# A change to a kernel

A Trainium2 kernel in raw Bass. Each change is traced through the code before it is run; then its result is given, and at the end why.

## The inputs

From the reference program:

~~~python
D_MODEL = 1024
BATCH = 1
SEQ = 256
DEPTH = 2
GRID_W = 64
CTX_LEN = 256
N_MIXERS = 4
Q_BLOCK = 128
CHUNK = 64
ROPE_THETA = 10000.0
NORM_EPS = 1e-6
N_MOD = 9
D_FF = 2816
DIFF_HEADS = 8
DIFF_HEAD_DIM = D_MODEL // DIFF_HEADS // 2
RET_HEADS = 4
RET_KEY_DIM = D_MODEL // RET_HEADS
RET_VAL_DIM = 2 * D_MODEL // RET_HEADS
HGRN_EXPAND = 128
HGRN_HEADS = D_MODEL // HGRN_EXPAND
HGRN_KEY_DIM = HGRN_EXPAND
HGRN_VAL_DIM = D_MODEL // HGRN_HEADS
GQA_HEAD_DIM = 128
GQA_Q_HEADS = D_MODEL // GQA_HEAD_DIM
GQA_KV_HEADS = 2
GQA_GROUP = GQA_Q_HEADS // GQA_KV_HEADS
kernel_name = "hybrid_interleaved_diffusion_trunk"
_drawn_inputs = setup_inputs
def setup_inputs(seed: int = 0) -> dict:
    key = jax.random.key(seed)
    ks = jax.random.split(key, 32)
    D, F = D_MODEL, D_FF
    cnt = [len(range(m, DEPTH, N_MIXERS)) for m in range(N_MIXERS)]
    nA, nB, nC, nD = cnt
    def nrm(i, shape, scale):
        return jax.random.normal(ks[i], shape, jnp.float32) * scale
    gqa_in = D + 2 * GQA_KV_HEADS * GQA_HEAD_DIM
    return {
        "x": nrm(0, (BATCH, SEQ, D), 1.0),
        "c": nrm(1, (BATCH, D), 1.0),
        "ctx": nrm(2, (BATCH, CTX_LEN, D), 1.0),
        "c_ctx": nrm(3, (D,), 1.0),
        "mod_w": nrm(4, (DEPTH, D, N_MOD * D), 0.5 * D ** -0.5),
        "mod_b": nrm(5, (DEPTH, N_MOD * D), 0.02),
        "ffn1_w13": nrm(6, (DEPTH, D, 2 * F), D ** -0.5),
        "ffn1_w2": nrm(7, (DEPTH, F, D), F ** -0.5),
        "ffn2_w13": nrm(8, (DEPTH, D, 2 * F), D ** -0.5),
        "ffn2_w2": nrm(9, (DEPTH, F, D), F ** -0.5),
        "diff_w_in": nrm(10, (nA, D, 3 * D), D ** -0.5),
        "diff_w_out": nrm(11, (nA, D, D), D ** -0.5),
        "diff_lambda": nrm(12, (nA, 4, DIFF_HEAD_DIM), 0.1),
        "diff_subln_g": 1.0 + nrm(13, (nA, 2 * DIFF_HEAD_DIM), 0.02),
        "ret_w_in": nrm(14, (nB, D, 6 * D), D ** -0.5),
        "ret_w_out": nrm(15, (nB, 2 * D, D), (2 * D) ** -0.5),
        "ret_decay_exp": 5.0 + jnp.arange(RET_HEADS, dtype=jnp.float32) + nrm(16, (nB, 2, RET_HEADS), 0.1),
        "hgrn_w_in": nrm(17, (nC, D, 5 * D), D ** -0.5),
        "hgrn_w_out": nrm(18, (nC, D, D), D ** -0.5),
        "hgrn_lb_logits": nrm(19, (DEPTH, D), 0.1),
        "hgrn_norm_g": 1.0 + nrm(20, (nC, HGRN_VAL_DIM), 0.02),
        "gqa_w_in": nrm(21, (nD, D, gqa_in), D ** -0.5),
        "gqa_w_out": nrm(22, (nD, D, D), D ** -0.5),
        "gqa_q_norm_g": 1.0 + nrm(23, (nD, GQA_HEAD_DIM), 0.02),
        "gqa_k_norm_g": 1.0 + nrm(24, (nD, GQA_HEAD_DIM), 0.02),
        "final_norm_g": 1.0 + nrm(25, (D,), 0.02),
    }
def setup_inputs(seed=0):
    import zlib
    import numpy as np
    out = dict(_drawn_inputs(seed))
    spreads = {}
    factors = {'diff_lambda': 3.766, 'diff_subln_g': 8.0, 'final_norm_g': 2.808}
    for name, (base, spread) in spreads.items():
        noise = np.random.default_rng([zlib.crc32(name.encode()), seed]).standard_normal(out[name].shape)
        drawn = base * np.exp(spread * noise) if base else spread * noise
        out[name] = __import__('jax').numpy.asarray(drawn.astype(out[name].dtype))
    for name, factor in factors.items():
        out[name] = (out[name] * factor).astype(out[name].dtype)
    return out
~~~

## The kernel

This version passes the check below. Parts that the changes do not touch are left out, as marked.

~~~python
from contextlib import ExitStack
import concourse.bass as bass
from concourse import mybir
import numpy as np
ALU = mybir.AluOpType
ACT = mybir.ActivationFunctionType
AX = mybir.AxisListType
F32 = mybir.dt.float32
F32R = mybir.dt.float32r
P = 128
D = 1024
DT = D // P
LAT = 256
CTX = 256
TOK = LAT + CTX
# ... lines 16 to 23 left out
GRID_W = 64
# ... lines 25 to 28 left out
DH = 8
DD = 64
LAM_INIT = 0.8 - 0.6 * float(np.exp(np.float64(0.0)))
V = 4 * DH
AT_SUM, AT_SPREAD = 9, 11
AT_SQUARE, AT_HI, AT_LO = 7, 12, 13
V_STEPS = 4 * (DH - 1) + AT_HI + 1
RH = 4
RK = 256
# ... lines 38 to 47 left out
def rope_rows(n_tokens, head_dim):
    nq = head_dim // 4
    t = np.arange(n_tokens, dtype=np.float32)
    row, col = np.floor(t / GRID_W).astype(np.float32), np.mod(t, GRID_W).astype(np.float32)
    inv = np.float32(THETA) ** (-np.arange(nq, dtype=np.float32) * np.float32(2.0) / np.float32(head_dim // 2))
    cos, sin = [], []
    for pos in (row, col):
        ang = (inv[:, None] * pos[None, :]).astype(np.float32)
# ... lines 56 to 74 stand in the diff
def plan():
    phases = []
    at = dict(q=0, sa=0, sb=0, n=0, x=0, u=0, xh=0, nm=0, st=0, sq=0, fold=0, half=0, xp=0, unit=START_UNITS)
    def add(kind, q=0, s=0, sa=0, sb=0, n=0, x=0, u=0, **kw):
# ... lines 79 to 81 left out
        if kind == "norm":
            parts = kw["T"] // LAT
            made = (dict(x=DT, xh=2 * DT, nm=DT, st=1, sq=DT) if at["n"] == 0 else
                    dict(xp=parts * DT // 2, xh=parts * DT, nm=parts * DT, st=parts, sq=POOLED + 2 * parts, fold=3 * parts - 2,
                         half=parts - 1))
# ... lines 87 to 91 left out
    for L in range(DEPTH):
# ... lines 93 to 97 left out
        if L == 0:
            add("diff_qk", q=4, s=4, units=3)
            add("diff_v", q=2, s=2)
            add("diff_attn", x=DH)
# ... lines 102 to 115 left out
    for before, ph in zip(phases, phases[1:]):
# ... lines 117 to 122 left out
def row(t, i):
    if isinstance(i, int):
        return t[:, i, :]
    return t[:, bass.ds(i, 1), :].rearrange("p a b -> p (a b)")
def trunk(nc, tokens, columns, cond_rows, row_params, mod_start, mod_rows, f1_w13, f1_w2, f2_w13, f2_w2,
          diff_w_in, diff_w_out, ret_w_in, ret_w_out, consts, out):
# ... lines 129 to 132 left out
    with ExitStack() as stack:
        def sb(name, shape, dt=F32, where=stack):
            return where.enter_context(nc.sbuf_tensor(name, shape, dt))
        def sem(name):
            return stack.enter_context(nc.semaphore(name))
# ... lines 138 to 144 left out
        tmp = sb("tmp", [P, 5, TOK])
        keep = sb("keep", [P, C_KEEP])
        ones = sb("ones", [P, P])
        modT = sb("modT", [P, DEPTH * MODT, 2])
        cols_in = sb("cols_in", [P, COLUMNS])
        modb = cols_in[:, 0:DEPTH * MODT]
        gcols = cols_in[:, DEPTH * MODT:DEPTH * MODT + DT + 1]
        cond_in = cols_in[:, DEPTH * MODT + DT + 1:]
        cond = sb("cond", [P, DT, 2])
# ... lines 154 to 160 stand in the diff
        later, earlier, twice = (modw[:, n * 2 * LAT:(n + 1) * 2 * LAT].rearrange("p (k t) -> p k t", k=2)
                                 for n in range(3))
        ex_odd = modw[:].rearrange("p (b j t) -> p b j t", b=2, j=2)
# ... lines 164 to 166 left out
        with ExitStack() as g:
            oh = sb("oh", [P, 2 * D // P, LAT], F32R, where=g)
            ol = sb("ol", [P, 2 * D // P, LAT], F32R, where=g)
        extra_hi, extra_lo = (flat(uh[:, a:a + 4, :]).rearrange("p (k c) -> p k c", c=CW) for a in (4, 8))
        region = sb("region", [P, 2 * FT * TOK])
        taken = [0]
        def part(*shape, at=None):
            a = taken[0] if at is None else at
            n = int(np.prod(shape))
            taken[0] = a + n
            assert taken[0] <= 2 * FT * TOK
            names = "abcd"[:len(shape)]
            flat = region[:, a:a + n]
            if len(shape) == 1:
                return flat
            return flat.rearrange(f"p ({' '.join(names)}) -> p {' '.join(names)}",
                                  **{k: v for k, v in zip(names[1:], shape[1:])})
        rows_in = part(4 * DD + 2 * RH, at=0)
        lamr = rows_in[:, 0:4 * DD].rearrange("p (a d) -> p a d", a=4)
        decr = rows_in[:, 4 * DD:]
        lamp = part(2, DD)
        start_w = {tile: (part(DT, P) if tile in START_MADE else part(D))
# ... lines 189 to 191 left out
        cond_one = region[0:1, start_end - 2 * D:start_end]
        def start_junk(d):
            a = start_end - 2 * (DT - d + 1) * D if d > 1 else start_end + 4 * TOK
            return region[:, a:a + D], region[:, a + D:a + 2 * D]
        qk = part(2 * DH, TOK, at=0)
        vd = part(TT, D)
# ... lines 198 to 200 left out
        droped = part(2, LAT)
        qr = part(DT, LAT, at=0)
        kr = part(DT, TOK)
# ... lines 204 to 207 left out
        rroped = part(2, 2, LAT, at=taken[0] - 4 * LAT)
# ... lines 209 to 222 left out
        pt = stack.enter_context(nc.psum_tensor("pt", [P, 8, TOK], F32))
        SUM, BC = 7, 6
# ... lines 225 to 253 left out
        rope_landed, swapped, rope_terms, roped = (sem("rope_landed"), sem("swapped"), sem("rope_terms"),
                                                   sem("roped"))
# ... lines 256 to 259 left out
        pv_done, o_copied, o_squared, o_summed = sem("pv_done"), sem("o_copied"), sem("o_squared"), sem("o_summed")
        hvar_ready, hrstd_ready, hbcast_ready = sem("hvar_ready"), sem("hrstd_ready"), sem("hbcast_ready")
        o_scaled, o_hi = sem("o_scaled"), sem("o_hi")
        g_step, g_act, expo_ready = sem("g_step"), sem("g_act"), sem("expo_ready")
# ... lines 264 to 269 stand in the diff
        w13 = {1: f1_w13, 2: f2_w13}
        w2 = {1: f1_w2, 2: f2_w2}
        junk = [flat(pt[:, 4:6, :]), flat(pt[:, 6:8, :])]
        def units_of(L, group):
# ... lines 274 to 301 left out
        def start_out(tile):
            return pt[:, (SUM, 4, 5)[START_MADE.index(tile) % 3], 0:2]
# ... lines 304 to 313 left out
        def _(sp):
# ... lines 315 to 341 left out
            sp.dma_start(keep[:], consts[:, 0:C_KEEP]).then_inc(keep_landed, 16)
# ... lines 343 to 351 left out
            for ph in phases:
# ... lines 353 to 366 left out
                elif kind in ("diff_qk", "diff_v", "ret_q", "ret_k", "ret_v", "ret_gate"):
                    w, col0, count = {"diff_qk": (diff_w_in, 0, 4), "diff_v": (diff_w_in, 2 * D, 2),
# ... lines 369 to 372 left out
                    if kind == "diff_v":
                        sp.wait_ge(x_even, ph["xp"])
                        sp.dma_start(droped, consts[:, C_DROPE:C_RROPE].rearrange("p (a t) -> p a t", a=2)).then_inc(rope_landed, 16)
                    if kind == "ret_v":
                        sp.wait_ge(x_even, ph["xp"])
                        sp.dma_start(rroped, consts[:, C_RROPE:C_ALL].rearrange("p (a b t) -> p a b t", a=2, b=2)).then_inc(rope_landed, 16)
# ... lines 379 to 391 left out
        def _(pool):
            nc.gpsimd.memset(ones[:], 1.0).then_inc(ones_ready, 1)
# ... lines 394 to 401 left out
            def add(ph, e, T):
# ... lines 403 to 405 left out
                nc.gpsimd.tensor_tensor(ssq[:, 0:T], ssq[:, 0:T], tmp[:, e % 2, 0:T], ALU.add).then_inc(sq_added, 1)
# ... lines 407 to 453 left out
        def _(act):
# ... lines 455 to 469 left out
            def square(d, cut):
                nc.scalar.activation(tmp[:, d % 2, cut], hT[:, d, cut], ACT.Square).then_inc(sq_ready, 1)
# ... lines 472 to 477 left out
            def copy_out(ph, dst, T, i, s):
                for t in range(2):
                    tile_done((ph["sa"], ph["sb"])[s] + i, s, t, 2 * (ph["q"] + i) + s)
                    nc.scalar.copy(row(dst, 4 * i + 2 * s + t)[:, 0:T], pt[:, 2 * s + t, 0:T]).then_inc(evac[s], 1)
                split(ph["q"] + i + 1, s, late=is_late(ph))
            def decay_logs():
                act.wait_ge(g_step, 1)
                y = hvar[:, 0:2 * RH]
                nc.scalar.activation(y, lgam, ACT.Exp, scale=-float(np.log(2.0))).then_inc(g_act, 1)
# ... lines 487 to 513 left out
            for n_ph, ph in enumerate(phases):
# ... lines 515 to 566 left out
                elif kind == "up":
                    def pair(i):
                        for t in range(2):
                            tile_done(s0[0] + i, 0, t, 2 * (q0 + i))
                            nc.scalar.activation(tmp[:, t, 0:T], pt[:, t, 0:T], ACT.Silu).then_inc(evac[0], 1)
                        if not (isinstance(i, int) and q0 == 0):
                            split(q0 + i + 1, 0, late=late)
                        for t in range(2):
                            act.wait_ge(evac[1], 2 * (s0[1] + i) + t + 1)
                            nc.scalar.copy(row(uh, 2 * i + t)[:, 0:T], tmp[:, 2 + t, 0:T]).then_inc(u_hi_done, 1)
# ... lines 577 to 600 left out
                elif kind in ("diff_v", "ret_v"):
                    dst, count = (vd, 2) if kind == "diff_v" else (vr, 4)
# ... lines 603 to 616 left out
                elif kind == "diff_attn":
# ... lines 618 to 633 left out
                    def square_o(h):
# ... lines 635 to 637 left out
                        nc.scalar.activation(tmp[:, h % 2, :], pt[:, 5 + h % 2, :], ACT.Square).then_inc(o_squared, 1)
                        nc.scalar.copy(orawd[:, h, :], pt[:, 5 + h % 2, :]).then_inc(o_copied, 1)
                    def hi_o(h):
                        act.wait_ge(o_scaled, h + 1)
                        nc.scalar.copy(xh[:, h, :], tmp[:, 2 + h % 2, :]).then_inc(o_hi, 1)
# ... lines 643 to 650 left out
                elif kind == "ret_attn":
                    def square_r(h):
# ... lines 653 to 655 left out
                        nc.scalar.activation(tmp[:, 0:2, :].rearrange("p a c -> p (a c)"),
                                             orawr[:, 4 * h:4 * h + 4, :].rearrange("p a c -> p (a c)"),
                                             ACT.Square).then_inc(rsquared, 1)
# ... lines 659 to 664 left out
                elif kind == "ret_gate":
                    def gate_pair(i):
                        for s in range(2):
                            for t in range(2):
                                tile_done(s0[s] + i, s, t, 2 * (q0 + i) + s)
                                nc.scalar.activation(tmp[:, t, 0:LAT], pt[:, 2 * s + t, 0:LAT], ACT.Silu).then_inc(evac[s], 1)
                            split(q0 + i + 1, s, late=late)
                            for t in range(2):
                                act.wait_ge(gated, 4 * i + 2 * s + t + 1)
                                nc.scalar.copy(row(oh, 4 * i + 2 * s + t), tmp[:, 2 + t, 0:LAT]).then_inc(gate_hi, 1)
                    act.wait_ge(rsummed, RH)
# ... lines 676 to 679 left out
        def _(dve):
# ... lines 681 to 710 left out
            def late_bias(u, odd):
                dve.wait_ge(unit_step, UNIT_STEPS * (u - START_UNITS + 1))
                two = slice(2 * u, 2 * u + 2) if isinstance(u, int) else bass.ds(2 * u, 2)
# ... lines 714 to 718 left out
            def norm_mean(at, blocks, bank):
                dve.wait_ge(sum_ready, at + 1)
                mean(var[:, blocks], pt[:, bank, 0:blocks.stop - blocks.start], D).then_inc(var_ready, 1)
            def fold(ph, t, i, cut):
# ... lines 723 to 727 left out
                nc.vector.tensor_tensor(ssq[:, cut], ssq[:, cut], tmp[:, t, cut], ALU.add).then_inc(sq_folded, 1)
            def take_half(ph, half):
                before, cut = ph["before"], slice(half * LAT, (half + 1) * LAT)
                for t in range(2):
# ... lines 732 to 738 left out
                    nc.vector.scalar_tensor_tensor(hT[:, d, cut], pt[:, 2 * half + t, 0:LAT], gate[:, d, half:half + 1],
                                                   hT[:, d, cut], ALU.mult, ALU.add).then_inc(evac[half], 1)
# ... lines 741 to 743 left out
            def gate_columns(norm):
# ... lines 745 to 749 left out
                nc.vector.tensor_scalar(gate[:], modT[:, m0:m0 + DT, :], 1.0 if sub == 1 else 0.5, None,
                                        ALU.mult).then_inc(gate_ready, 1)
            def decay_logs():
# ... lines 753 to 767 left out
                link(nc.vector.tensor_scalar(nlgam, lgam, -1.0, None, ALU.mult), wait=False)
                for k in range(2):
                    link(nc.vector.tensor_scalar(bias_f[:, k:2 * RH:2], lgam[:, 0:RH], float(CTX - k * P), None, ALU.mult), wait=False)
                    link(nc.vector.tensor_scalar(bias_b[:, k:2 * RH:2], lgam[:, RH:2 * RH], float(LAT + k * P), None, ALU.mult), wait=False)
                for k in range(2):
                    link(nc.vector.tensor_scalar(later[:, k], gap, -float(k * P), 0.0, ALU.add, ALU.max), wait=False)
                    link(nc.vector.tensor_scalar(earlier[:, k], gap, -float(k * P), 0.0, ALU.add, ALU.min), wait=False)
                    link(nc.vector.tensor_scalar(twice[:, k], gap, float(k * P), 1.0, ALU.is_equal, ALU.add), wait=False)
                assert step[0] == G_STEPS
                dve.wait_ge(g_step, G_STEPS)
            def decays(h):
                if h >= 2:
                    dve.wait_ge(rprobs, h - 1)
                nc.vector.tensor_scalar(dec[:, h % 2, 0:2], earlier, nlgam[:, RH + h:RH + h + 1], None,
                                        ALU.mult).then_inc(expo_ready, 1)
                dve.wait_ge(expo_ready, h + 1)
                nc.vector.scalar_tensor_tensor(dec[:, h % 2, 0:2], later, lgam[:, h:h + 1], dec[:, h % 2, 0:2],
                                               ALU.mult, ALU.add).then_inc(dec_sum, 1)
            def decay_products(h):
                dve.wait_ge(dec_exp, 5 * h + 1)
                nc.vector.tensor_tensor(dec[:, h % 2, 0:2], dec[:, h % 2, 0:2], twice, ALU.mult).then_inc(dec_done, 1)
                dve.wait_ge(dec_exp, 5 * h + 5)
                nc.vector.tensor_tensor(dec[:, h % 2, 2:4], dec[:, h % 2, 2:4],
                                        tmp[:, 2 + h % 2, :].rearrange("p (k t) -> p k t", k=2), ALU.add).then_inc(dec_done, 1)
# ... lines 792 to 819 left out
            mean(var, pt[:, BC, 0:TT], D).then_inc(var_ready, 1)
            start_products(0)
            for n_ph, ph in enumerate(phases):
                kind, q0, s0, T = ph["kind"], ph["q"], (ph["sa"], ph["sb"]), ph.get("T")
                late = is_late(ph)
                if kind == "final":
# ... lines 826 to 828 left out
                    for d in range(DT):
                        nc.vector.scalar_tensor_tensor(ylast[:, d], hT[:, d, 0:LAT], gcols[:, d:d + 1],
                                                       pt[:, BC, 0:LAT], ALU.mult, ALU.mult).then_inc(y_done, 1)
                elif kind == "norm" and ph["n"] == 0:
                    def start_tile(k):
                        nc.vector.tensor_tensor(start_sq[k], hT[:, k, :], pt[:, BC, :], ALU.mult).then_inc(normed, 1)
# ... lines 835 to 862 left out
                    nc.vector.tensor_tensor(lamp, lamr[:, 0:4:2, :], lamr[:, 1:4:2, :], ALU.mult).then_inc(lam_step, 1)
# ... lines 864 to 866 left out
                elif kind == "norm":
                    n, L, first = ph["n"], ph["L"], 3 * ph["sub"]
                    m0 = L * MODT + first * DT
                    before, after = ph["before"], phases[n_ph + 1]
                    def scaled_tile(half, k):
# ... lines 872 to 874 left out
                        nc.vector.scalar_tensor_tensor(tmp[:, k % 4, cut], hT[:, k, cut], sc1[:, k, half:half + 1],
                                                       pt[:, BC + half, 0:LAT], ALU.mult, ALU.mult).then_inc(normed, 1)
# ... lines 877 to 884 left out
                    dve.wait_ge(unit_ready, units_of(L, first + 1))
# ... lines 886 to 925 left out
                elif kind == "up":
                    u0 = ph["unit"]
                    def pair(i, units, unit_first=False):
# ... lines 929 to 938 left out
                        for t in range(2):
                            tile_done(s0[1] + i, 1, t, 2 * (q0 + i) + 1)
                            dve.wait_ge(evac[0], 2 * (s0[0] + i) + t + 1)
                            nc.vector.tensor_tensor(tmp[:, 2 + t, 0:T], tmp[:, t, 0:T], pt[:, 2 + t, 0:T],
                                                    ALU.mult).then_inc(evac[1], 1)
                        for t in range(2):
                            dve.wait_ge(u_hi_done, ph["u"] + 2 * i + t + 1)
                            nc.vector.tensor_tensor(row(ul, 2 * i + t)[:, 0:T], tmp[:, 2 + t, 0:T],
                                                    row(uh, 2 * i + t)[:, 0:T].bitcast(F32), ALU.subtract).then_inc(u_ready, 1)
# ... lines 948 to 960 left out
                elif kind == "down":
                    nc_ = len(ph["rows"])
                    dve.wait_ge(gate_ready, ph["n"])
                    for m in range(4 * nc_):
                        j, e = divmod(m, nc_)
                        g = j % 2
                        if e == nc_ - 1 and not (ph["split"] and j == 3):
                            for t in range(2):
                                tile_done(s0[g] + j // 2, g, t, 2 * q0 + m)
                                d = 2 * j + t
                                for b in range(T // LAT):
                                    cut = slice(b * LAT, (b + 1) * LAT)
                                    ins = nc.vector.scalar_tensor_tensor(hT[:, d, cut], pt[:, 2 * g + t, cut], gate[:, d, b:b + 1],
                                                                         hT[:, d, cut], ALU.mult, ALU.add)
# ... lines 975 to 985 left out
                elif kind in ("ret_q", "ret_k"):
                    for i in range(1 if kind == "ret_q" else 0, 2):
                        for s in range(2):
# ... lines 989 to 996 stand in the diff
                        dve.wait_ge(lam_step, 3)
                        nc.vector.tensor_scalar(neglam, neglam, -LAM_INIT, None, ALU.add).then_inc(lam_step, 1)
                        nc.vector.tensor_scalar(subg, gcols[:, DT:DT + 1], 1.0 - LAM_INIT, None, ALU.mult).then_inc(lam_step, 1)
                        dve.wait_ge(lam_step, 5)
                    else:
                        decay_logs()
                        decays(0)
# ... lines 1004 to 1025 stand in the diff
                        for i in range(count):
                            values_pair(i, leave=(i == count - 1))
                    else:
                        with dve.Fori(0, count) as i:
                            values_pair(i)
                elif kind == "diff_attn":
                    def row_max(u, b):
# ... lines 1033 to 1036 left out
                        nc.vector.tensor_scalar(shift[:, 2 * b:2 * b + 2], top[:, 2 * b:2 * b + 2], -(DD ** -0.5), None,
                                                ALU.mult).then_inc(shifted, 1)
                    def mix(u, b):
# ... lines 1040 to 1047 left out
                        nc.vector.scalar_tensor_tensor(ratio[:, b:b + 1], m[:, 0:1], neglam, ratio[:, 2 + b:3 + b], ALU.mult,
                                                       ALU.mult).then_inc(ratio_ready, 1)
                        dve.wait_ge(ratio_ready, 2 * v + 2)
                        nc.vector.scalar_tensor_tensor(e[:, 0, 0:nk], e[:, 1, 0:nk], ratio[:, b:b + 1],
                                                       e[:, 0, 0:nk], ALU.mult, ALU.add).then_inc(mixed, 1)
                    def square_masses(h):
# ... lines 1054 to 1056 left out
                        nc.vector.scalar_tensor_tensor(mass_eps[:, TT * (h % 2):TT * (h % 2 + 1)], m0, EPS, m0, ALU.mult,
                                                       ALU.mult).then_inc(mass_squared, 1)
# ... lines 1059 to 1061 left out
                    def mean_o(h):
                        dve.wait_ge(o_summed, h + 1)
                        dve.wait_ge(mass_squared, h + 1)
                        nc.vector.scalar_tensor_tensor(hvar[:, TT * h:TT * (h + 1)], pt[:, SUM, 0:TT], 1.0 / P,
                                                       mass_eps[:, TT * (h % 2):TT * (h % 2 + 1)], ALU.mult,
                                                       ALU.add).then_inc(hvar_ready, 1)
                    def scale_o(h):
# ... lines 1069 to 1072 left out
                        nc.vector.scalar_tensor_tensor(tmp[:, 2 + h % 2, :], orawd[:, h, :], subg, pt[:, SUM, :],
                                                       ALU.mult, ALU.mult).then_inc(o_scaled, 1)
                    def lo_o(h):
                        dve.wait_ge(o_hi, h + 1)
                        nc.vector.tensor_tensor(xl[:, h, :], tmp[:, 2 + h % 2, :], xh[:, h, :].bitcast(F32),
                                                ALU.subtract).then_inc(x_ready, 1)
                    for v in range(V_STEPS):
# ... lines 1080 to 1083 left out
                        for at, step in ((AT_SUM, mean_o), (AT_SPREAD, scale_o), (AT_LO, lo_o)):
                            if at <= v + 1 < at + 4 * DH and (v + 1 - at) % 4 == 0:
                                step((v + 1 - at) // 4)
                        if v + 2 < V:
                            row_max(v // 2 + 1, v % 2)
                elif kind == "ret_attn":
                    def copy_r(h):
# ... lines 1091 to 1096 stand in the diff
                            decay_products(h)
                        dve.wait_ge(dec_done, 2 * h + 2)
                        dve.wait_ge(rscored, h + 1)
                        if h >= 2:
                            dve.wait_ge(rpv, h - 1)
                        nc.vector.scalar_tensor_tensor(aTr[:, h % 2].rearrange("p k t -> p (k t)"),
                                                       pt[:, 2 * (h % 2):2 * (h % 2) + 2, :].rearrange("p k t -> p (k t)"),
                                                       RK ** -0.5, dec[:, h % 2].rearrange("p k t -> p (k t)"),
# ... lines 1105 to 1111 stand in the diff
                    dve.wait_ge(rbcast, 1)
                    for h in range(RH):
                        nc.vector.tensor_tensor(orawr[:, 4 * h:4 * h + 4, :], orawr[:, 4 * h:4 * h + 4, :],
                                                pt[:, 4 + h:5 + h, 0:LAT].broadcast_to([P, 4, LAT]),
                                                ALU.mult).then_inc(rscaled, 1)
                elif kind == "ret_gate":
                    dve.wait_ge(rscaled, RH)
                    def gate_pair(i):
                        for s in range(2):
                            if not (isinstance(i, int) and s == 0):
                                rest(2 * (q0 + i + 1) + s, s, late=late)
                            for t in range(2):
                                dve.wait_ge(evac[s], 2 * (s0[s] + i) + t + 1)
                                dve.wait_ge(x_ready, ph["x"] + 4 * i + 2 * s + t - 1)
                                nc.vector.tensor_tensor(tmp[:, 2 + t, 0:LAT], tmp[:, t, 0:LAT],
                                                        row(orawr, 4 * i + 2 * s + t), ALU.mult).then_inc(gated, 1)
                            for t in range(2):
                                tile = 4 * i + 2 * s + t
                                dve.wait_ge(gate_hi, tile + 1)
                                nc.vector.tensor_tensor(row(ol, tile), tmp[:, 2 + t, 0:LAT], row(oh, tile).bitcast(F32),
# ... lines 1132 to 1136 left out
        def _(pe):
            def products(chunk, s, out_set, use, nk, hi, lo, T, start, stop, between=None, by_row=None, weights=None):
                w_hi, w_lo = weights or (wh[:, s], wl[:, s])
                def one(t, k, parts):
                    a, b = start and k == 0, stop and k == nk - 1
                    cut = slice(t * P, (t + 1) * P)
                    bank = pt[:, 2 * out_set + t, 0:T]
                    if "hi" in parts:
# ... lines 1145 to 1173 left out
            def claim(s, set_use, t):
                if not (isinstance(set_use, int) and set_use == 0):
# ... lines 1176 to 1187 left out
            def start_products(d):
                halves = TOK // LAT
                for s in range(2):
# ... lines 1191 to 1193 left out
                    for t in range(2):
                        cut, bank = slice(t * P, (t + 1) * P), pt[:, 2 * s + t, :]
                        nc.tensor.matmul(bank, wh[:, s, d, cut], xh[:, d, :], start=(d == 0), stop=False)
                        nc.tensor.matmul(bank, wl[:, s, d, cut], xh[:, d, :], start=False, stop=False)
                pe.wait_ge(x_ready, d + 1)
                for s in range(2):
                    for t in range(2):
                        cut, bank = slice(t * P, (t + 1) * P), pt[:, 2 * s + t, :]
                        ins = nc.tensor.matmul(bank, wh[:, s, d, cut], xl[:, d, :], start=False, stop=(d == DT - 1))
                        if d == DT - 1:
                            ins.then_inc((first_tile_done[s], chunk_done)[t], 1)
# ... lines 1205 to 1217 stand in the diff
                pe.wait_ge(rcopied, RH)
                for h in range(RH):
                    for b in range(LAT // P):
                        column = hrstd[:, 2 * h + b:2 * h + b + 1]
                        ins = nc.tensor.matmul(pt[:, 4 + h, b * P:(b + 1) * P], column.broadcast_to([P, P]), ident,
# ... lines 1223 to 1230 left out
            def first_pair(ph, halves, second):
                norm = ph["before"]
                for half in halves:
                    cut = slice(half * LAT, (half + 1) * LAT)
# ... lines 1235 to 1294 left out
            for b in range(TT):
                ins = nc.tensor.matmul(pt[:, BC, b * P:(b + 1) * P], rstd[:, b:b + 1].broadcast_to([P, P]), ident,
# ... lines 1297 to 1304 left out
            for ph in phases:
# ... lines 1306 to 1316 left out
                elif kind in ("diff_qk", "ret_q", "ret_k", "ret_gate"):
                    count, T = {"diff_qk": (4, TOK), "ret_q": (2, LAT), "ret_k": (2, TOK), "ret_gate": (4, LAT)}[kind]
# ... lines 1319 to 1325 left out
                    if kind == "ret_gate":
                        linear_pair(ph, 0, T, [lambda: sum_r(RH - 1), spread_r])
                    with pe.Fori(0 if kind == "ret_k" else 1, count) as i:
                        linear_pair(ph, i, T)
                    if kind == "diff_qk":
# ... lines 1331 to 1348 stand in the diff
                                for k in range(DT):
                                    nc.tensor.matmul(at, xh[:, k, cut], wh[:, s, k, :], start=(k == 0), stop=False)
                                    nc.tensor.matmul(at, xh[:, k, cut], wl[:, s, k, :], start=False, stop=False)
                                    ins = nc.tensor.matmul(at, xl[:, k, cut], wh[:, s, k, :], start=False, stop=(k == DT - 1))
# ... lines 1353 to 1356 left out
                    with pe.Fori(1, count) as i:
                        natural_pair(i, False)
                elif kind == "diff_attn":
                    def score(u, b):
# ... lines 1361 to 1364 left out
                        for j in range(2):
                            half = slice(j * DD, (j + 1) * DD)
                            ins = nc.tensor.matmul(pt[:, 2 * b + j, 0:nk],
                                                   qk[half, h, g * LAT + b * P:g * LAT + (b + 1) * P],
                                                   qk[half, DH + h, k0:k0 + nk], start=True, stop=True)
# ... lines 1370 to 1398 left out
                    pe.wait_ge(roped, 16)
# ... lines 1400 to 1416 left out
                elif kind == "ret_attn":
# ... lines 1418 to 1439 left out
                    pe.wait_ge(roped, 32)
# ... lines 1441 to 1447 left out
                elif kind == "down":
# ... lines 1449 to 1466 left out
                    if ph["split"]:
# ... lines 1468 to 1472 left out
                        for i, (m, e, half) in enumerate(passes):
                            cut = slice(half * LAT, (half + 1) * LAT)
                            first, final = half not in halves[:i], half not in halves[i + 1:]
                            fresh = all(m != before for before, _, _ in passes[:i])
                            spent = all(m != after for after, _, _ in passes[i + 1:])
                            for t in range(2):
                                if first:
                                    claim(half, s0[half] + 2 - half, t)
                                bank = pt[:, 2 * half + t, 0:LAT]
                                for k in range(ph["rows"][e]):
                                    if t == 0 and fresh:
                                        piece(2 * q0 + m, k)
                                    kk, w_cut = first_row(ph, e) + k, slice(t * P, (t + 1) * P)
                                    nc.tensor.matmul(bank, wh[:, m % 2, k, w_cut], hi(kk)[:, cut], start=(first and k == 0), stop=False)
                                    nc.tensor.matmul(bank, wl[:, m % 2, k, w_cut], hi(kk)[:, cut], start=False, stop=False)
                                    ins = nc.tensor.matmul(bank, wh[:, m % 2, k, w_cut], lo(kk)[:, cut], start=False,
# ... lines 1489 to 1499 left out
def chunked(w):
    *lead, k, n = w.shape
    w = w.reshape(*lead, k // P, P, n // CW, CW)
    return np.moveaxis(w, -2, -4).swapaxes(-2, -3).reshape(*lead, n // CW, P, k // P * CW)
def columns_of(v):
    return np.asarray(v).reshape(-1, P).T
def laid_out(inputs):
# ... lines 1507 to 1512 stand in the diff
        "columns": np.concatenate([columns_of(a["mod_b"]), columns_of(a["final_norm_g"]), columns_of(a["diff_subln_g"]),
                                   cond.reshape(2, DT, P).transpose(2, 1, 0).reshape(P, 2 * DT)], axis=1),
        "cond_rows": cond.reshape(1, 2 * D),
        "row_params": np.concatenate([a["diff_lambda"].reshape(-1), a["ret_decay_exp"].reshape(-1)]),
        "mod_start": first.transpose(2, 1, 0, 3).reshape(DT, P, D),
        "mod_rows": a["mod_w"].transpose(0, 2, 1).reshape(DEPTH, MODT, P, D),
# ... lines 1519 to 1525 stand in the diff
    import concourse.bacc as bacc
    from concourse.bass_utils import run_bass_kernel_spmd
    nc = bacc.Bacc("TRN2", target_bir_lowering=False, num_devices=1)
    arrays, args = {}, []
    for name, a in laid_out(inputs).items():
        a = np.ascontiguousarray(a)
        arrays[f"in_{name}"] = a
        args.append(nc.dram_tensor(f"in_{name}", a.shape, mybir.dt.from_np(a.dtype), kind="ExternalInput").ap())
# ... lines 1534 to 1536 left out
    return r.results[0]["latent_out"].transpose(2, 1, 0).reshape(1, LAT, D)
~~~

## The check

Each version is built for the chip and then run in the instruction-level simulator with its race detector on. The run must end, and the outputs must be finite and agree with the reference within bounds. A version can fail by a data race, a semaphore race, a deadlock, NaN or inf, wrong values, a read of memory that it has not written, or a refusal by the build. The simulator fills memory that was never written with NaN and refuses most reads of bytes that still belong to an earlier tile.

## Change 1, to the kernel above

~~~diff
--- before.py
+++ after.py
@@ -56,19 +56,21 @@
         cos += [np.cos(ang), np.cos(ang)]
         sin += [-np.sin(ang), np.sin(ang)]
     return np.concatenate(cos).astype(np.float32), np.concatenate(sin).astype(np.float32)
+def rope_order():
+    return np.arange(RK).reshape(2, 2, RK // 4).transpose(1, 0, 2).reshape(RK)
 def swap_rows(half):
     m = np.zeros((P, P), np.float32)
     m[np.arange(P), np.arange(P) ^ half] = 1.0
     return m
 def shape_constants():
     dcos, dsin = rope_rows(LAT, DD)
-    rcos, rsin = rope_rows(LAT, RK)
+    rcos, rsin = (table[rope_order()] for table in rope_rows(LAT, RK))
     gap = np.arange(LAT, dtype=np.float32)[None, :] - np.arange(P, dtype=np.float32)[:, None]
-    parts = [np.eye(P, dtype=np.float32), swap_rows(DD // 4), swap_rows(RK // 4), gap,
+    parts = [np.eye(P, dtype=np.float32), swap_rows(DD // 4), gap,
              np.tile(dcos, (2, 1)), np.tile(dsin, (2, 1)), rcos[:P], rcos[P:], rsin[:P], rsin[P:]]
     return np.ascontiguousarray(np.concatenate(parts, axis=1))
 COLUMNS = DEPTH * MODT + DT + 1 + 2 * DT
-C_KEEP = 3 * P + LAT
+C_KEEP = 2 * P + LAT
 C_DROPE = C_KEEP
 C_RROPE = C_DROPE + 2 * LAT
 C_ALL = C_RROPE + 4 * LAT
@@ -154,7 +156,7 @@
         sc1 = sb("sc1", [P, DT, 2])
         gate = sb("gate", [P, DT, 2])
         small = sb("small", [P, 192])
-        ident, swap_d, swap_r, gap = keep[:, 0:P], keep[:, P:2 * P], keep[:, 2 * P:3 * P], keep[:, 3 * P:]
+        ident, swap_d, gap = keep[:, 0:P], keep[:, P:2 * P], keep[:, 2 * P:]
         ssq = tmp[:, 4, :]
         modw = sb("modw", [P, 2 * DT * P])
         modw_slot = modw[:].rearrange("p (s k) -> p s k", s=2)
@@ -264,6 +266,7 @@
         dec_sum, dec_exp, dec_done = sem("dec_sum"), sem("dec_exp"), sem("dec_done")
         rscored, rprobs, rpv, rcopied, rsquared, rsummed = (sem("rscored"), sem("rprobs"), sem("rpv"),
                                                             sem("rcopied"), sem("rsquared"), sem("rsummed"))
+        rfolded = sem("rfolded")
         rvar, rrstd, rbcast, rscaled = sem("rvar"), sem("rrstd"), sem("rbcast"), sem("rscaled")
         gated, gate_hi = sem("gated"), sem("gate_hi")
         y_done, stored = sem("y_done"), sem("stored")
@@ -989,8 +992,7 @@
                             rest(2 * (q0 + i + 1) + s, s, late=late)
                 elif kind in ("diff_v", "ret_v"):
                     diff = kind == "diff_v"
-                    per, count, base = (4, 2, 0) if diff else (2, 4, 16)
-                    cos_sin = (lambda t: (droped[:, 0], droped[:, 1])) if diff else (lambda t: (rroped[:, 0, t % 2], rroped[:, 1, t % 2]))
+                    count = 2 if diff else 4
                     if diff:
                         dve.wait_ge(lam_exp, 1)
                         nc.vector.tensor_tensor(neglam, lam_e[:, 1:2], lam_e[:, 0:1], ALU.subtract).then_inc(lam_step, 1)
@@ -1004,22 +1006,30 @@
                         decays(1)
                         decay_products(0)
                         decay_products(1)
-                    def rope(r, bank, tile, table):
-                        cos, sin = table
+                    def rope(r, bank, tile):
                         dve.wait_ge(swapped, r + 1)
-                        nc.vector.tensor_tensor(tmp[:, bank % 2, 0:LAT], pt[:, bank, 0:LAT], sin, ALU.mult).then_inc(rope_terms, 1)
-                        nc.vector.tensor_tensor(tile, tile, cos, ALU.mult).then_inc(rope_terms, 1)
+                        nc.vector.tensor_tensor(tmp[:, bank % 2, 0:LAT], pt[:, bank, 0:LAT], droped[:, 1], ALU.mult).then_inc(rope_terms, 1)
+                        nc.vector.tensor_tensor(tile, tile, droped[:, 0], ALU.mult).then_inc(rope_terms, 1)
                         dve.wait_ge(rope_terms, 2 * r + 2)
                         nc.vector.tensor_tensor(tile, tile, tmp[:, bank % 2, 0:LAT], ALU.add).then_inc(roped, 1)
+                    def rope_pair(p, tiles):
+                        other = tmp[:, 0, :].rearrange("p (k t) -> p k t", k=2)
+                        for k in range(2):
+                            nc.vector.tensor_tensor(other[:, k], tiles[:, 1 - k], rroped[:, 1, k], ALU.mult).then_inc(rope_terms, 1)
+                        nc.vector.tensor_tensor(tiles, tiles, rroped[:, 0], ALU.mult).then_inc(rope_terms, 1)
+                        dve.wait_ge(rope_terms, 2 * 2 * DH + 3 * p + 3)
+                        nc.vector.tensor_tensor(tiles, tiles, other, ALU.add).then_inc(roped, 2)
                     dve.wait_ge(rope_landed, 16 if diff else 32)
                     for s in range(2):
                         dve.wait_ge(evac[s], 2 * s0[s])
                     def values_pair(i, leave=False):
                         for s in range(2):
-                            for e in range(per):
-                                r = base + 2 * per * i + per * s + e
-                                tile = row(qk, 8 * i + 4 * s + e) if diff else row((qr, kr)[s], 2 * i + e)
-                                rope(r, 4 + (per * s + e) % 4, tile[:, 0:LAT], cos_sin(e))
+                            if diff:
+                                for e in range(4):
+                                    rope(8 * i + 4 * s + e, 4 + e, row(qk, 8 * i + 4 * s + e)[:, 0:LAT])
+                            else:
+                                two = slice(2 * i, 2 * i + 2) if isinstance(i, int) else bass.ds(2 * i, 2)
+                                rope_pair(2 * i + s, (qr, kr)[s][:, two, 0:LAT])
                             if not (leave and s == 1):
                                 rest(2 * (q0 + i + 1) + s, s, late=late)
                     if diff:
@@ -1091,6 +1101,12 @@
                         dve.wait_ge(rpv, h + 1)
                         nc.vector.tensor_copy(orawr[:, 4 * h:4 * h + 4, :].rearrange("p k t -> p (k t)"),
                                               pt[:, 4:6, :].rearrange("p k t -> p (k t)")).then_inc(rcopied, 1)
+                    def fold_r(h):
+                        dve.wait_ge(rsquared, h + 1)
+                        nc.vector.tensor_tensor(tmp[:, 0, :], tmp[:, 0, :], tmp[:, 1, :], ALU.add).then_inc(rfolded, 1)
+                        if h < RH - 1:
+                            dve.wait_ge(rfolded, 2 * h + 1)
+                            nc.vector.tensor_tensor(tmp[:, 0, 0:LAT], tmp[:, 0, 0:LAT], tmp[:, 0, LAT:], ALU.add).then_inc(rfolded, 1)
                     for h in range(RH):
                         if h >= 2:
                             decays(h)
@@ -1105,7 +1121,9 @@
                                                        ALU.mult, ALU.mult).then_inc(rprobs, 1)
                         if h:
                             copy_r(h - 1)
+                            fold_r(h - 1)
                     copy_r(RH - 1)
+                    fold_r(RH - 1)
                     dve.wait_ge(rsummed, RH)
                     mean(hvar[:, 0:2 * RH], pt[:, SUM, 0:2 * RH], RV).then_inc(rvar, 1)
                     rest(2 * (q0 + 1), 0, late=late)
@@ -1205,13 +1223,13 @@
             def x_tiles(T):
                 return (lambda k: xh[:, k, 0:T]), (lambda k: xl[:, k, 0:T])
             def sum_r(h):
-                pe.wait_ge(rsquared, h + 1)
+                parts = 1 if h < RH - 1 else 2
+                pe.wait_ge(rfolded, 2 * h + 3 - parts)
                 for b in range(2):
-                    for e in range(4):
+                    for e in range(parts):
                         at = e * LAT + b * P
-                        ins = nc.tensor.matmul(pt[:, SUM, 2 * h + b:2 * h + b + 1],
-                                               tmp[:, at // TOK, at % TOK:at % TOK + P], ones[:, 0:1],
-                                               start=(e == 0), stop=(e == 3))
+                        ins = nc.tensor.matmul(pt[:, SUM, 2 * h + b:2 * h + b + 1], tmp[:, 0, at:at + P], ones[:, 0:1],
+                                               start=(e == 0), stop=(e == parts - 1))
                 ins.then_inc(rsummed, 1)
             def spread_r():
                 pe.wait_ge(rrstd, 1)
@@ -1331,18 +1349,17 @@
                         pe.wait_ge(unit_step, UNIT_STEPS * (ph["unit"] + ph["units"] - START_UNITS))
                 elif kind in ("diff_v", "ret_v"):
                     diff = kind == "diff_v"
-                    per, count, base = (4, 2, 0) if diff else (2, 4, 16)
+                    count = 2 if diff else 4
                     def natural_pair(i, first):
                         for s in range(2):
                             pe.wait_ge(lo_ready, 2 * (2 * (q0 + i) + s + 1))
                             claim(s, s0[s] + i, 1)
-                            for e in range(per):
-                                r = base + 2 * per * i + per * s + e
-                                tile = row(qk, 8 * i + 4 * s + e) if diff else row((qr, kr)[s], 2 * i + e)
-                                if not (first and per * s + e < 4):
+                            for e in range(4 if diff else 0):
+                                r = 8 * i + 4 * s + e
+                                if not (first and s == 0):
                                     pe.wait_ge(roped, r - 3)
-                                nc.tensor.matmul(pt[:, 4 + (per * s + e) % 4, 0:LAT], swap_d if diff else swap_r,
-                                                 tile[:, 0:LAT], start=True, stop=True).then_inc(swapped, 1)
+                                nc.tensor.matmul(pt[:, 4 + e, 0:LAT], swap_d, row(qk, r)[:, 0:LAT], start=True,
+                                                 stop=True).then_inc(swapped, 1)
                             for n in range(TT):
                                 at = pt[:, 2 * s + n // 2, (n % 2) * CW:(n % 2 + 1) * CW]
                                 cut = slice(n * P, (n + 1) * P)
@@ -1507,6 +1524,7 @@
     a = {name: np.asarray(v) for name, v in inputs.items()}
     both = np.concatenate([a["x"][0], a["ctx"][0]])
     cond = np.stack([a["c"][0], a["c_ctx"]])
+    ret_cols = np.concatenate([np.arange(2 * D).reshape(-1, RK)[:, rope_order()].reshape(-1), np.arange(2 * D, a["ret_w_in"].shape[2])])
     first = a["mod_w"][0][:, 0:D].reshape(DT, P, DT, P)
     return {
         "tokens": both.T.reshape(DT, P, TOK).transpose(1, 0, 2),
@@ -1519,7 +1537,7 @@
         "ffn1_w13": chunked(a["ffn1_w13"]), "ffn1_w2": chunked(a["ffn1_w2"]),
         "ffn2_w13": chunked(a["ffn2_w13"]), "ffn2_w2": chunked(a["ffn2_w2"]),
         "diff_w_in": chunked(a["diff_w_in"][0]), "diff_w_out": chunked(a["diff_w_out"][0]),
-        "ret_w_in": chunked(a["ret_w_in"][0]), "ret_w_out": chunked(a["ret_w_out"][0]),
+        "ret_w_in": chunked(a["ret_w_in"][0][:, ret_cols]), "ret_w_out": chunked(a["ret_w_out"][0]),
         "shape_constants": shape_constants(),
     }
 def kernel(**inputs):
~~~

### Trace

**Step 1. The diff in order.**
- `rope_order()` is new. It permutes the retention rope tables, and `swap_rows(RK // 4)` leaves the constants.
- `C_KEEP` falls from 640 to 512 columns, and `ident, swap_d, gap` are recut.
- A semaphore `rfolded` is added.
- The ret_v side of DVE gets `rope_pair`: no PSUM, `tmp[:, 0, :]`, three `rope_terms` and 2 on `roped` per pair.
- The diff side keeps `rope`, with `r = 8 * i + 4 * s + e` and bank `4 + e`.
- `fold_r` is added to ret_attn on DVE, over `tmp[:, 0:2]`.
- `sum_r` on PE waits on `rfolded` and reads only `tmp[:, 0]`.
- The PE swap matmuls go for ret.
- `ret_cols` permutes the first 2D columns of `ret_w_in`.

**Step 2. Constants layout.** The parts are eye 128, swap_d 128 and gap 256, so 512 = 2P + LAT. `ident` is 0:128, `swap_d` 128:256, `gap` 256:512. The diff tables take 2·256 from 512, and rcos/rsin take 4·256 after that. The loads use `C_DROPE`, `C_RROPE` and `C_ALL`, which move along. `swap_r` was read only by the removed matmul among the printed lines. The offsets agree.

**Step 3. Does the permutation give the same rope?** `arange(256).reshape(2,2,64).transpose(1,0,2)` gives 0–63, 128–191, 64–127, 192–255. Tile 0 holds 0–63 and 128–191, and tile 1 holds 64–127 and 192–255. The old partner was i ^ 64: 0↔64 and 128↔192, so partition p of one tile pairs with partition p of the other. The tables take the same order, so tile 0 gets −sin of row and column, and tile 1 gets +sin. `other[:, k] = tiles[:, 1 - k] * rroped[:, 1, k]` is therefore swapped·sin. `rroped` is "p (a b t)" over rcos lo, rcos hi, rsin lo, rsin hi, so `rroped[:, 0]` is cos for both tiles. Values match.

**Step 4. Are the weight columns the right ones?** The reference shape is 6D columns. Four heads of 256 give D for q and D for k, so 2D is eight blocks of 256, each permuted alike; the remaining 4D pass through. The scores are dot products over the head dimension, invariant when q and k share a permutation. The context columns of `kr` beyond LAT are not rotated, but they are permuted through the same weights. The old code also roped only 0:LAT. No value changes beyond rounding.

**Step 5. Semaphore counts for rope.** Diff has r from 0 to 15: 32 `rope_terms`, 16 `roped`. Ret has p = 2i + s from 0 to 7. For p = 0 the wait is 32 + 3 = 35, exactly after three increments; p = 4 gives 47; p = 7 gives 56 = 32 + 24. `roped` ends at 16 + 8·2 = 32, the value in `pe.wait_ge(roped, 32)`. No intermediate wait on `roped` remains in ret, since `range(4 if diff else 0)` is empty. `swapped` is waited on only in the diff `rope`, which has r + 1 up to 16, and PE makes 16. Counts close.

**Step 6. Who writes qr/kr before the first DVE read?** Formerly `swapped` stood before them. Now the printed `dve.wait_ge(evac[s], 2 * s0[s])` stands before the loop. ACT `copy_out` increments `evac[s]` twice per set use, so every ret_q and ret_k copy has finished. `rope_landed` 32 covers `rroped`. PE no longer reads qr/kr in ret_v and first does so behind `roped` 32. Both directions are ordered.

**Step 7. Hazards inside rope_pair.** The in-place `tiles * cos` follows two DVE reads of the same tiles: write after read in one FIFO queue. The skill page on VectorE says the next op's start awaits the pipe's drain, though that does not make a read after write safe. The read after write is the final add, guarded by the full `rope_terms` wait. The next pair rewriting `other` is again write after read only. In passing `rope`, row `bank % 2` was rewritten two tiles after the add that read it, on the same ground. `tmp[:, 0, 256:512]` is newly used; decay work uses rows 2 and 3, ACT's printed squares on row 0 come in norms and after `rcopied`. No rival is visible.

**Step 8. Operand legality.** `qr[:, two, 0:LAT]` is [128, 2, 256], `kr` strides TOK between tiles, and `other` is [128, 2, 256]. All are SBUF fp32 and start at partition 0. The dynamic `bass.ds(2 * i, 2)` has the form used in `late_bias`. `then_inc(roped, 2)` is a compute increment of 2; the overview page of the Trainium skill speaks of compute semaphores incrementing by 1, yet no printed check refuses 2. This remains a small doubt.

**Step 9. Fold counts.** h = 0 makes `rfolded` 1 and 2; h = 1 makes 3, 4; h = 2 makes 5, 6; h = 3 makes 7. The inner waits are 2h + 1 = 1, 3, 5, exactly the first add. `sum_r` waits 2h + 3 − parts: 2, 4, 6, and 7 for h = 3 with parts = 2. Squares of four tiles fill rows 0 and 1 as 1024 columns. After one add, row 0 holds tiles 0+2 and 1+3; after the second, 0:256 holds all. For h = 3 the two halves are accumulated by two matmuls, e = 0 start and e = 1 stop, with `at` = 0, 256 and 128, 384. The sum is complete, and each group closes before the next starts in bank 7.

**Step 10. Can ACT overwrite rows 0:2 too soon?** `rsummed` now follows PE's read, which follows both folds. `square_r`'s own waits (lines 653–655) are left out; if they wait on `rsummed` h for reuse, the chain also covers row 1. ret_gate waits `rsummed` RH before writing row `t`. Any ordering that protected PE's old reads also protects the folds.

**Step 11. Does DVE's new wait on `rsquared` close a cycle?** At trip h = 1, fold_r(0) needs square 0, which needs copy_r(0), issued just before. At h = 2, fold_r(1) needs square 1, which may need sum_r(0) on PE, released by `rfolded` 2 from the previous trip. At the end, fold_r(3) may need sum_r(2), released by 6. A cycle would need ACT to place head 2's decay exponentials before square 0 or head 3's before square 1, since `decays(2)` now follows fold_r(0) and `decays(3)` follows fold_r(1), or PE to hold sum_r(h − 2) behind a later head. ACT lines 659–664 and PE lines 1418–1439 are left out. The printed lines show no such order; sum_r(RH − 1) stands in ret_gate, ahead of nothing DVE needs first.

**Step 12. Weighing.** No fault is found on printed lines. The riskiest new access is the fold's in-place use of `tmp[:, 0:2]`, closed by `dve.wait_ge(rsquared, h + 1)` and `pe.wait_ge(rfolded, 2 * h + 3 - parts)`. The remaining risks are a deadlock from hidden ACT order, then the increment of 2. The forecast is a pass.

Verdict before the run: it passes the check (chance of passing: 84 in 100).

### Result

The version failed with a data race.

~~~text
RaceCondition: Single-core race (core 0)
WRITE(region) without proper synchronization with prior op READ(region) which is DVE instruction #1558, but this WRITE is only synchronized with DVE instructions through #1552.
Prior Instruction I-5204 : DVE TensorTensor out=[dt.float32@tmp_set+256:[[2560, 128], [1, 256]]] in=[dt.float32@region_set:R[DVE_tmp_5207][[22528, 128], [1, 256]], dt.float32@region_set+22272:[[22528, 128], [1, 256]]] op=AluOpType.mult  update:S[rope_terms]++1
Current Instruction I-5209 : DVE TensorTensor out=[dt.float32@region_set:R[DVE_tmp_5207][[22528, 128], [1, 512]]] in=[dt.float32@region_set:R[DVE_tmp_5207][[22528, 128], [1, 512]], dt.float32@region_set+21504:[[22528, 128], [1, 512]]] op=AluOpType.mult  update:S[rope_terms]++1
~~~

## Trying a fix

Step 7 meets this place but clears it by queue order. I-5204 is the `k = 1` multiply, reading `tiles[:, 0]` with table +22272 (21504 + 512 + 256). I-5209 is `tiles * rroped[:, 0]`, written in place over that tile. DVE instruction #1558 is the read, while the write is synchronized only through #1552. The change turned the swapped operand from PSUM into the tiles themselves, and `rope_pair` waits only before its last add. A repair must wait for both reads, `rope_terms` at 32 + 3p + 2, before the in-place multiply. The same slip stands between pairs: the next pair writes `other` with no printed wait for the previous add that reads it. That add ends at `roped` 16 + 2p, so a wait there, before the multiplies, covers it. `fold_r` has its waits.

~~~diff
--- before.py
+++ after.py
@@ -1015,6 +1015,8 @@
                     def rope_pair(p, tiles):
                         other = tmp[:, 0, :].rearrange("p (k t) -> p k t", k=2)
+                        dve.wait_ge(roped, 2 * DH + 2 * p)
                         for k in range(2):
                             nc.vector.tensor_tensor(other[:, k], tiles[:, 1 - k], rroped[:, 1, k], ALU.mult).then_inc(rope_terms, 1)
+                        dve.wait_ge(rope_terms, 2 * 2 * DH + 3 * p + 2)
                         nc.vector.tensor_tensor(tiles, tiles, rroped[:, 0], ALU.mult).then_inc(rope_terms, 1)
                         dve.wait_ge(rope_terms, 2 * 2 * DH + 3 * p + 3)
~~~

The wait at 34 + 3p is met by the two multiplies just before it, and the wait on `roped` by 16 from the diff side plus 2 per earlier pair, so neither can deadlock. Together they order both writes after the reads. The new cost is two more waits on loop values. A second fault in the folds or in ACT's left-out waits may have been hidden, since the first run ended inside ret_v. A pass is likely. Chance of passing: 85 in 100.

The patched version passed the check.

The pass confirms that the two waits satisfy the check, and with it the hidden ACT and PE orders; the patched version was not run on a chip. It cures the reported fault and keeps the whole change. It adds two waits to each pair. The wait on `roped` was not tested alone, and whether `rest` already orders it cannot be seen.

## Why change 1 failed

The deciding rule comes from the message: a write over bytes that an earlier DVE instruction read through another view needs a completed wait or an explicit drain that covers that read, even on one engine. In the passing `rope` the sine product read PSUM, so the in-place cosine product overwrote nothing unwaited.

Chip harm is unclear: the Trainium skill's VectorE page reports stale data for a read after a write on this engine, and its drain picture has inputs consumed first, yet an op not held starts earlier.

The trace in hindsight. Step 7 visited the exact pair and closed it wrongly: "write after read in one FIFO queue". It took queue order as completion and leaned on the drain, leaving out the page's statement that an op not held starts earlier. It cleared the next pair's rewrite of `other` on the same ground, which is no ordering for this checker either; only the left-out `rest` could have supplied one.

The same step's claim that passing `rope` reused row `bank % 2` "on the same ground" is false. There `dve.wait_ge(rope_terms, 2 * r + 2)` for the intervening tile waits on instructions issued after the earlier add, so that add is covered before the row is rewritten. Step 12 consequently ranked the folds as riskiest. Step 7's list of ACT's printed squares on row 0 also left out `square_o` in diff_attn, an omission that is not the reported fault.

Step 8's doubt about `then_inc(roped, 2)` was no fault for this check: the patched version keeps it.

To carry over. When a DVE operation writes bytes that an earlier DVE operation read through another view, in place or not, look for a wait or an explicit drain before the write that covers the reader; queue order alone does not satisfy this checker. When citing old buffer reuse as precedent, find the intervening wait that covered it.
